# A change to a kernel

A Trainium2 kernel in raw Bass. Each change is traced through the code before it is run; then its result is given, and at the end why.

## The inputs

From the reference program:

~~~python
D_MODEL = 1024
BATCH = 1
SEQ = 512
DEPTH = 2
CTX_LEN = 256
GRID_W = 64
N_EVEN = (DEPTH + 1) // 2
N_ODD = DEPTH // 2
EPS = 1e-6
N_MOD = 6
D_FF = 4 * D_MODEL
C_HYENA = D_MODEL // 2
HYENA_ORDER = 2
HYENA_SHORT_W = 3
N_BANDS = 16
FILTER_EMB = 1 + 2 * N_BANDS
FILTER_HIDDEN = 64
DECAY_MIN = math.log(100.0) / 1.5
DECAY_MAX = math.log(100.0) / 0.3
DIFF_HEAD_DIM = 64
DIFF_V_DIM = 2 * DIFF_HEAD_DIM
DIFF_HEADS = (D_MODEL // 2) // DIFF_V_DIM
C_DIFF = DIFF_HEADS * DIFF_V_DIM
QK_WIDTH = DIFF_HEADS * 2 * DIFF_HEAD_DIM
HY_WIDTH = 3 * C_HYENA
D_EVEN_IN = HY_WIDTH + 2 * QK_WIDTH + C_DIFF
EVEN_SPLITS = (HY_WIDTH, HY_WIDTH + QK_WIDTH, HY_WIDTH + 2 * QK_WIDTH)
KV_START = HY_WIDTH + QK_WIDTH
ROPE_AXIS = DIFF_HEAD_DIM // 2
ROPE_BASE = 10000.0
Q_BLOCK = 128
D_RNN = 1280
RG_BLOCKS = 16
RG_BS = D_RNN // RG_BLOCKS
RG_CONV_W = 4
RG_CONV_LEFT = 2
RG_C = 8.0
kernel_name = 'hybrid_hyena_diffattn_rglru_dit'
~~~

The reference program's inputs, by name, type and shape:

~~~text
x: float32 [1, 512, 1024]
c: float32 [1, 1024]
ctx: float32 [1, 256, 1024]
c_ctx: float32 [1024]
ada_w: float32 [2, 1024, 6144]
ada_b: float32 [2, 6144]
norm1_g: float32 [2, 1024]
norm2_g: float32 [2, 1024]
mlp_w1: float32 [2, 1024, 4096]
mlp_w2: float32 [2, 4096, 1024]
final_g: float32 [1024]
ev_w_in: float32 [1, 1024, 3072]
ev_w_out: float32 [1, 1024, 1024]
hy_short_w: float32 [1, 3, 1536]
hy_short_b: float32 [1, 1536]
hy_f_w1: float32 [1, 33, 64]
hy_f_b1: float32 [1, 64]
hy_f_w2: float32 [1, 64, 64]
hy_f_b2: float32 [1, 64]
hy_f_w3: float32 [1, 64, 2048]
hy_f_b3: float32 [1, 2048]
hy_f_freq: float32 [1, 64]
hy_f_decay: float32 [1, 2, 2, 512]
hy_bias: float32 [1, 2, 512]
df_lq1: float32 [1, 64]
df_lk1: float32 [1, 64]
df_lq2: float32 [1, 64]
df_lk2: float32 [1, 64]
df_subln_g: float32 [1, 128]
od_w_in: float32 [1, 1024, 2560]
od_w_out: float32 [1, 1280, 1024]
rg_conv_w: float32 [1, 4, 1280]
rg_conv_b: float32 [1, 1280]
rg_wa: float32 [1, 2, 16, 80, 80]
rg_ba: float32 [1, 2, 1280]
rg_wx: float32 [1, 2, 16, 80, 80]
rg_bx: float32 [1, 2, 1280]
rg_lam: float32 [1, 2, 1280]
~~~

## The kernel

This version passes the check below. Parts that the changes do not touch are left out, as marked.

~~~python
import math
from contextlib import ExitStack
import numpy as np
import concourse.bass as bass
from concourse import mybir
F32 = mybir.dt.float32
F32R = mybir.dt.float32r
ALU = mybir.AluOpType
ACT = mybir.ActivationFunctionType
AX = mybir.AxisListType
P = 128
D = 1024
KT = D // P
LAT, CTX = 512, 256
TOK = LAT + CTX
TT = TOK // P
LT, CT = LAT // P, CTX // P
EPS = 1e-6
CH = 512
CHT = CH // P
HEADS = 4
HD = 64
DFF = 4096
DR = 1280
RT = DR // P
RB = 80
NCHUNK = 4
WCOLS = 256
RING = 4
LAM_INIT = 0.8 - 0.6 * math.exp(-0.3 * 0)
ADA_BLOCKS = 6 * D // WCOLS
# ... lines 32 to 40 left out
U_EVIN = 0
U_EVOUT = U_EVIN + 24
U_MLP0 = U_EVOUT + 8
U_ODIN = U_MLP0 + 64
U_ODOUT = U_ODIN + 20
U_MLP1 = U_ODOUT + 8
ADA_PER_CHUNK = ADA_BLOCKS // NCHUNK
ADA_LOAD = (1, 4, 6, 8, 12, 14)
ADA_AFTER = (1, 3, 5, 9, 11, 13)
TILES = {}
# ... lines 51 to 54 left out
    TILES[_name] = len(_order)
# ... lines 56 to 58 left out
    TILES[_name] = len(_order)
# ... lines 60 to 71 left out
FREED = []
# ... lines 73 to 82 left out
COL = {}
# ... lines 84 to 88 left out
CHUNK_T = 5
RECTS = []
PAIRS = []
# ... lines 92 to 101 left out
NP_ = len(PAIRS)
GATE_TILES = [(ch, d, m) for ch in range(2) for d in range(2) for m in range(CHUNK_T)]
# ... lines 104 to 133 left out
def backbone(nc, A, out):
    C = {n: A[n] for n in A if n.startswith("k_")}
    with ExitStack() as ctx:
        def sb(name, shape, at=ctx, dt=F32):
            return at.enter_context(nc.sbuf_tensor(name, shape, dt))
        def sem(name):
            return ctx.enter_context(nc.semaphore(name))
        XT = sb("XT", [P, KT, TOK])
        ring = sb("ring", [P, RING, KT * WCOLS])
        ident = sb("ident", [P, P])
        ones = sb("ones", [P, P])
# ... lines 145 to 148 left out
        rs = sb("rs", [P, TOK])
        tmpA = sb("tmpA", [P, 2, TOK])
        tmpB = sb("tmpB", [P, 2, TOK])
# ... lines 152 to 155 left out
        M = ctx.enter_context(nc.psum_tensor("M", [P, 4, 512], F32))
        Mf = M[:, :, :].rearrange("p a b -> p (a b)")
        with ExitStack() as s:
# ... lines 159 to 170 left out
            decay = sb("decay", [P, 2048], s)
            hyb = sb("hyb", [1, 1024], s)
# ... lines 173 to 179 stand in the diff
            with ExitStack() as s2:
                xin = sb("xin", [P, TT, D], s2)
            with ExitStack() as s2:
                hsum = sb("hsum", [P, TT, CH], s2)
                hdif = sb("hdif", [P, TT, CH], s2)
        with ExitStack() as s:
            vt = sb("vt", [P, TT, CH], s)
            qk = sb("qk", [P, 8, TOK], s)
            V = sb("V", [P, TT, CH], s)
            with ExitStack() as s2:
                xn = sb("xn", [P, 2, KT, TOK], s2, F32R)
# ... lines 191 to 195 left out
            with ExitStack() as s2:
                osb = sb("osb", [P, HEADS, TOK], s2)
                E = sb("E", [P, 4, TOK], s2)
                Am = sb("Am", [P, 2, TOK], s2)
                aT = sb("aT", [P, TT, TOK], s2)
                mx = sb("mx", [P, 48], s2)
# ... lines 202 to 207 stand in the diff
            con_ctx = sb("con_ctx", [P, 2, CT, CTX], s)
            KR = 2
# ... lines 210 to 213 left out
            Z = sb("Z", [P, 4, TOK], s)
            sb("keep_stats", [P, 4 * 48], s)
            x12 = sb("x12", [P, 8, TOK], s)
        with ExitStack() as s:
            mixr = sb("mixr", [P, 2, KT, TOK], s, F32R)
            sb("keep_osb2", [P, HEADS, TOK], s)
            ws_o = sb("ws_o", [P, 2, 2, KT * P], s, F32R)
        with ExitStack() as s:
            xm = sb("xm", [P, 2, KT, TOK], s, F32R)
            hT = sb("hT", [P, 2, 8, TOK], s, F32R)
            ws_m = sb("ws_m", [P, 2, 2, KT * P], s, F32R)
            araw = sb("araw", [P, KT * WCOLS], s)
            aacc1 = sb("aacc1", [P, 2, WCOLS], s)
        with ExitStack() as s:
            gel = sb("gel", [P, RT, LAT], s)
            xc = sb("xc", [P, RT, TOK], s)
            with ExitStack() as s2:
                xo = sb("xo", [P, 2, KT, TOK], s2, F32R)
                ws_d = sb("ws_d", [P, 2, 2, KT * P], s2, F32R)
# ... lines 233 to 240 left out
        with ExitStack() as s:
            sb("keep_gel", [P, RT, LAT], s)
            gelr = sb("gelr", [P, 2, RT, LAT], s, F32R)
            ws_g = sb("ws_g", [P, 2, 2, RT * P], s, F32R)
        with ExitStack() as s:
            xf = sb("xf", [P, KT, LAT], s)
# ... lines 247 to 260 left out
        wgd = nc.dram_tensor("wgd", (2, P, 2, 2, NP_, P), F32, kind="Internal").ap()
        x12d = nc.dram_tensor("x12d", (8, P, TOK), F32, kind="Internal").ap()
        w_in = [sem(f"w_in{i}") for i in range(RING)]
        wh_ready = sem("wh_ready")
        wl_ready = sem("wl_ready")
        ada_used = [sem("ada_used_dve"), sem("ada_used_pe")]
# ... lines 267 to 271 left out
        ada1_summed = sem("ada1_summed")
        y_full = sem("y_full")
# ... lines 274 to 279 stand in the diff
        h2_ready = sem("h2_ready")
        mix_hi = sem("mix_hi")
        mix_lo = sem("mix_lo")
        ss_copied = sem("ss_copied")
        acc_full = sem("acc_full")
        acc_free = {"a": sem("acc_free_act"), "d": sem("acc_free_dve")}
# ... lines 286 to 297 left out
        mod_ready = sem("mod_ready")
        hid_mm = sem("hid_mm")
        hid_arg = sem("hid_arg")
        hid_act = sem("hid_act")
# ... lines 302 to 306 left out
        kst_ready = sem("kst_ready")
        kst_out = [sem(f"kst_out{i}") for i in range(KS)]
        sq_ready = sem("sq_ready")
        ss_full = sem("ss_full")
        ms_ready = sem("ms_ready")
        rms_ready = sem("rms_ready")
# ... lines 313 to 319 left out
        rope_done = sem("rope_done")
# ... lines 321 to 344 left out
        wg_zero = sem("wg_zero")
        wg_built = sem("wg_built")
# ... lines 347 to 354 left out
        hh_ready = sem("hh_ready")
# ... lines 356 to 363 left out
        def col(name, m=0):
            i, at, _ = COL[name]
            return cols[:, i, at + m:at + m + 1]
# ... lines 367 to 372 stand in the diff
        @block.sync
        def _(sp):
            def load_block(b, src, i=None, per=0):
                old = b - RING
                if old >= B_EVIN:
                    need = LAST_UNIT[old] + 1
                    sp.wait_ge(wl_ready, need if i is None else i * per + need)
                elif old >= 0:
                    sp.wait_ge(ada_used[old % 2], old // 2 + 1)
                _, kt, n = src.shape
                dst = ring[:, b % RING, 0:kt * n].rearrange("p (k n) -> p k n", k=kt)
# ... lines 384 to 441 left out
            def mlp_stream(b0, layer):
# ... lines 443 to 447 left out
                with sp.Fori(0, NCHUNK) as i:
                    for j in range(4):
                        load_block(b0 + j, w1c[bass.ds(i * 4 + j, 1)].rearrange("c p k n -> p (c k) n"), i, 16)
                    for j in range(4):
                        src = w2c[bass.ds(i, 1)].rearrange("c p k n -> p (c k) n")[:, :, j * WCOLS:(j + 1) * WCOLS]
# ... lines 453 to 470 left out
        def _(pe):
            def claim(n, i=None, per=0):
                if n >= 2:
                    by, k = FREED[n - 2]
                    pe.wait_ge(acc_free[by], k if i is None else i * per + k)
            def arrived(b):
                pe.wait_ge(w_in[b % RING], 16 * (b // RING + 1))
            def split(u, i=None, per=0):
                pe.wait_ge(wl_ready, u + 1 if i is None else i * per + u + 1)
            def project(n, u, rhs, kt=KT, both=True, ready=None):
                s = n % 2
# ... lines 482 to 488 stand in the diff
                                             start=(k == 0 and x == 0), stop=(k == kt - 1 and x == 2))
                return last
# ... lines 491 to 497 left out
            for k in range(KT):
                claim(k)
# ... lines 500 to 505 stand in the diff
                last = pe.matmul(Mf[0:64, a:z], fw1[:, :], feats[:, a:z], start=True, stop=True)
            last.then_inc(hid_mm, 1)
            pe.wait_ge(hid_act, 1)
# ... lines 509 to 511 left out
            def ada_columns(j, src, i=None):
                for m in range(2):
                    for c in range(2):
                        at = 4 * j + 2 * m + c
                        if i is not None:
                            at = i * (4 * ADA_PER_CHUNK) + at
# ... lines 518 to 520 left out
            def ada_pair(x):
# ... lines 522 to 528 left out
                last.then_inc(ada_used[1], 1)
            def ada_finish(x):
                pe.wait_ge(arow_ready, x + 1)
                for m in range(2):
                    at = 4 * (2 * x + 1) + 2 * m
                    last = pe.transpose(M[:, 3, at:at + 2], arow[0:2, m * P:(m + 1) * P], ident[0:2, 0:2])
                last.then_inc(arow_turned, 1)
# ... lines 536 to 541 stand in the diff
            for o in range(2):
                for t in range(TT):
# ... lines 544 to 546 left out
                    for f in range(2):
                        c0 = (2 * o + f) * CH
# ... lines 549 to 552 left out
                for tab, nt, t0 in ((fil_lat, LT, 0), (fil_ctx, CT, LT)):
                    for m in range(nt):
                        for part, src in ((0, hsum), (1, hdif)):
                            claim(kn)
                            for t in range(nt):
                                last = pe.matmul(acc[:, kn % 2, 0:CH], tab[:, part, t, m * P:(m + 1) * P],
                                                 src[:, t0 + t, :], start=(t == 0), stop=(t == nt - 1))
                            last.then_inc(acc_full, 1)
                            if part == 0:
                                ada_pair((kn - TILES["khat"]) // 2)
# ... lines 563 to 576 stand in the diff
                        pe.wait_ge(vt_ready, n0 + t - 1)
                    for c in range(CHT):
                        last = pe.transpose(M[:, t % 2, c * P:(c + 1) * P], src[:, c, t * P:(t + 1) * P], ident[:, :])
                    last.then_inc(vt_full, 1)
            def swapped(j):
                pe.wait_ge(qk_ready, j + 1)
                if j >= 2:
                    pe.wait_ge(rope_done, j - 1)
                pe.matmul(M[:, j % 2, :], swap[:, :], qk[:, j, 0:LAT], start=True, stop=True).then_inc(swap_full, 1)
            for j in range(24):
# ... lines 587 to 593 stand in the diff
                    to_time_major(stg, 0)
                if j == 9:
                    pe.wait_ge(acc_free["a"], FREED[TILES["v"] + 3][1])
# ... lines 597 to 654 left out
            for o in range(2):
# ... lines 656 to 667 left out
                for c in range(CHT):
# ... lines 669 to 676 left out
                    last.then_inc(acc_full, 1)
                if o == 0:
                    pe.wait_ge(acc_free["d"], FREED[TILES["inv0"] + 3][1])
                    to_time_major(Z, 2 * TT)
            for j in range(KT):
# ... lines 682 to 688 stand in the diff
                ada = 0
                with pe.Fori(0, NCHUNK) as i:
# ... lines 691 to 714 stand in the diff
            for ch in range(2):
                pe.wait_ge(ld_wg, 16 * (ch + 1))
                for d in range(2):
                    for m in range(CHUNK_T):
                        mine = [p for p, (c, _) in enumerate(PAIRS) if c == m]
                        for g in range(2):
# ... lines 721 to 726 left out
                            last.then_inc(acc_full, 1)
                            n += 1
            for j in range(KT):
# ... lines 730 to 741 stand in the diff
                claim(n)
                for k in range(KT):
                    last = pe.transpose(acc[:, n % 2, k * P:(k + 1) * P], xf[:, k, t * P:(t + 1) * P], ident[:, :])
                last.then_inc(acc_full, 1)
        @block.scalar
        def _(act):
            chain = [0]
            def link(ins):
                chain[0] += 1
                ins.then_inc(act_chain, 1)
                act.wait_ge(act_chain, chain[0])
            def full(n, i=None, per=0):
                act.wait_ge(acc_full, n + 1 if i is None else i * per + n + 1)
# ... lines 755 to 757 left out
            for k in range(KT):
                full(k)
                act.activation(XT[:, k, :], acc[:, k % 2, 0:TOK], ACT.Copy).then_inc(acc_free["a"], 1)
            for i in range(2):
# ... lines 762 to 767 stand in the diff
            act.activation(lams[:, 0:2], lams[:, 0:2], ACT.Exp).then_inc(lam_exp, 1)
            def hi_unit(u, i=None, per=0):
                b, raw = unit_raw(u)
                w = unit_ws(u)
                kt = RT if w is ws_g else KT
                k = 16 * (b // RING + 1)
                act.wait_ge(w_in[b % RING], k if i is None else i * 32 + k)
# ... lines 775 to 780 left out
            for o in range(2):
# ... lines 782 to 788 left out
                for m in range(12):
# ... lines 790 to 793 left out
                    act.activation(kst[:, kn % KS, :], acc[:, n % 2, 0:CH], ACT.Copy,
                                   scale=1.0 / (LAT if m < 8 else CTX)).then_inc(kst_ready, 1)
                    act.wait_ge(kst_ready, kn + 1)
                    act.sem_inc(acc_free["a"], 1)
                    if m % 2 == 0:
                        x = kn // 2
                        act.wait_ge(ada_used[1], x + 1)
                        if x >= 1:
# ... lines 802 to 818 stand in the diff
                        act.activation(dst[:, k, 0:w], tmpA[:, k % 2, 0:w], ACT.Copy, scale=col("final", k)
                                       ).then_inc(hi_ready, 1)
                        continue
                    for c, a, z in lat_ctx(both):
                        last = act.activation(dst[:, 0, k, a:z], tmpA[:, k % 2, a:z], ACT.Identity,
                                              scale=sc_n[:, layer, which, k, c:c + 1],
                                              bias=mods[:, layer, shift + k, c:c + 1])
                    last.then_inc(hi_ready, 1)
            for i in range(KS):
                act.wait_ge(kst_out[i], 16 * (24 // KS))
            act.wait_ge(h_sumdif, 2 * TT)
            act.wait_ge(mod_ready, 1)
# ... lines 831 to 837 stand in the diff
                    act.activation(dst[:, t, :], M[:, t % 2, :], ACT.Copy).then_inc(vt_ready, 1)
            for j in range(24):
                n = TILES["hyv"] + j
# ... lines 841 to 908 left out
            def mlp(n0, r0, both):
                w = TOK if both else LAT
                u0 = U_MLP0 if both else U_MLP1
                with act.Fori(0, NCHUNK) as i:
                    hi_unit(u0, i)
                    hi_unit(u0 + 1, i)
                    for j in range(8):
                        full(n0 + j, i, 16)
                        if j >= 2:
                            act.wait_ge(h2_ready, i * 8 + r0 + j - 1)
                        act.activation(tmpA[:, j % 2, 0:w], acc[:, (n0 + j) % 2, 0:w], ACT.Relu).then_inc(rl_ready, 1)
                        act.wait_ge(rl_ready, i * 8 + r0 + j + 1)
                        act.sem_inc(acc_free["a"], 1)
                        act.activation(hT[:, 0, j, 0:w], tmpA[:, j % 2, 0:w], ACT.Square).then_inc(h_ready, 1)
# ... lines 923 to 936 stand in the diff
                if j < RT:
                    act.activation(gel[:, j, :], acc[:, n % 2, 0:LAT], ACT.Gelu_apprx_tanh
                                   ).then_inc(acc_free["a"], 1)
                else:
                    act.activation(xc[:, j - RT, :], acc[:, n % 2, 0:TOK], ACT.Identity,
                                   scale=col("conv_w", RT + j), bias=col("conv_b", j - RT)).then_inc(u_mid, 1)
# ... lines 943 to 945 left out
            for group in GROUPS:
                for ch, d, m in group:
                    x = GATE_TILES.index((ch, d, m))
                    v = d * RT + CHUNK_T * ch + m
                    if x >= CHUNK_T:
                        act.wait_ge(hh_ready, x - CHUNK_T + 1)
                    for dst, bias in ((Rg, 0), (Ig, 1)):
                        full(n)
# ... lines 954 to 963 stand in the diff
                    if x >= 2:
                        act.wait_ge(bsq_ready, x - 1)
# ... lines 966 to 969 left out
                for ch, d, m in group:
                    x = GATE_TILES.index((ch, d, m))
                    act.wait_ge(bsq_ready, x + 1)
# ... lines 973 to 989 stand in the diff
                if t >= 2:
                    act.wait_ge(ot_sent[t % 2], 16 * (t // 2))
                act.activation(ot[:, t % 2, :], acc[:, n % 2, :], ACT.Copy).then_inc(out_ready, 1)
                act.wait_ge(out_ready, t + 1)
                act.sem_inc(acc_free["a"], 1)
        @block.vector
        def _(dve):
            chain = [0]
            def link(ins):
                chain[0] += 1
                ins.then_inc(dve_chain, 1)
                dve.wait_ge(dve_chain, chain[0])
            def full(n, i=None, per=0):
                dve.wait_ge(acc_full, n + 1 if i is None else i * per + n + 1)
# ... lines 1004 to 1006 left out
            for i in range(3):
                n = sum(x[1] for x in ROWS[i])
# ... lines 1009 to 1014 stand in the diff
            C3 = float(np.float32(2 * math.pi - C1 - C2))
            PI = float(np.nextafter(np.float32(math.pi), np.float32(0)))
            dve.wait_ge(ld_fil, 16 * 13)
# ... lines 1018 to 1023 stand in the diff
                link(dve.tensor_scalar(kk, kk, MAGIC, None, ALU.subtract))
# ... lines 1025 to 1030 stand in the diff
            link(dve.tensor_scalar(spl[:, 2, :], spl[:, 1, :], 2.0, None, ALU.add))
            link(dve.reciprocal(spl[:, 3, :], spl[:, 2, :]))
            link(dve.tensor_tensor(spl[:, 1, :], spl[:, 1, :], spl[:, 3, :], ALU.mult))
# ... lines 1034 to 1055 left out
            def modulation(l):
                src = M[:, 3, 0:96].rearrange("p (m c) -> p m c", c=2)
# ... lines 1058 to 1065 left out
            def ada_products(w, dst, step, then):
                for k in range(KT):
                    for c in range(2):
                        src = w[:, k * WCOLS:(k + 1) * WCOLS]
# ... lines 1070 to 1078 left out
            for o in range(2):
# ... lines 1080 to 1096 left out
                for x in range(o * TT, (o + 1) * TT):
                    b = 2 * x
                    dve.wait_ge(w_in[b % RING], 16 * (b // RING + 1))
                    if x >= 1:
                        dve.wait_ge(ada_full, x)
# ... lines 1102 to 1126 stand in the diff
                    dve.wait_ge(xr_ready, i * KT + k + 1)
                    for c, a, z in lat_ctx(both):
                        last = dve.tensor_scalar(tmpB[:, k % 2, a:z], tmpA[:, k % 2, a:z],
# ... lines 1130 to 1139 stand in the diff
                todo = [(tap, a, z) for _, a, z in lat_ctx(True) for tap in range(width) if tap != left]
                for x, (tap, a, z) in enumerate(todo):
# ... lines 1142 to 1151 left out
                taps(TILES["hyv"] + j, stg[:, j % 4, :], tap + 1, "short_w", 12, tap, 1, 3)
# ... lines 1153 to 1224 left out
            def mlp(n0, layer, both):
                by, k = FREED[n0 - 1]
                w = TOK if both else LAT
                h0 = 32 * layer
                with dve.Fori(0, NCHUNK) as i:
                    dve.wait_ge(acc_free["d"], i * 8 + k)
                    ada = 0
# ... lines 1232 to 1239 stand in the diff
                                              ).then_inc(h_steps, 1)
                            dve.wait_ge(h_steps, step)
                            dve.tensor_tensor(hT[:, 1, j, 0:w], tmpB[:, j % 2, 0:w],
                                              hT[:, 0, j, 0:w].bitcast(F32), ALU.subtract).then_inc(h2_ready, 1)
                            dve.wait_ge(h2_ready, i * 8 + h0 + j + 1)
# ... lines 1245 to 1250 stand in the diff
                                dve.wait_ge(ada1_summed, i * ADA_PER_CHUNK + ada)
                            else:
                                dve.wait_ge(ada1_summed, i * ADA_PER_CHUNK)
                            base = ada * (KT - 1)
                            def step(ins, k, i=i, base=base):
                                ins.then_inc(ada_steps, 1)
                                dve.wait_ge(ada_steps, i * (ADA_PER_CHUNK * (KT - 1)) + base + k + 1)
                            ada_products(araw[:, :], aacc1, step, ada_sum)
                            dve.wait_ge(ada_sum, i * ADA_PER_CHUNK + ADA_BLOCKS // 2 + ada + 1)
# ... lines 1260 to 1274 stand in the diff
                for ch, d, m in group:
                    x = GATE_TILES.index((ch, d, m))
                    s = x % CHUNK_T
# ... lines 1278 to 1282 left out
                for ch, d, m in group:
# ... lines 1284 to 1289 left out
                    if d == 0:
# ... lines 1291 to 1294 left out
                        dve.wait_ge(hh_ready, x + 1)
                    else:
                        link(dve.tensor_tensor_scan(hctx[:, ::-1], Rg[:, s, LAT:TOK][:, ::-1],
                                                    Ig[:, s, LAT:TOK][:, ::-1], 0.0, ALU.mult, ALU.add))
                        link(dve.tensor_tensor_scan(Tg[:, s, 0:LAT][:, ::-1], Rg[:, s, 0:LAT][:, ::-1],
                                                    Ig[:, s, 0:LAT][:, ::-1], hctx[:, 0:1], ALU.mult, ALU.add))
                        dve.tensor_tensor(hs[:, m, :], hs[:, m, :], Tg[:, s, 0:LAT], ALU.add).then_inc(hh_ready, 1)
# ... lines 1302 to 1312 stand in the diff
                _, raw = unit_raw(u)
                w = unit_ws(u)
                kt = RT if w is ws_g else KT
                pool.wait_ge(wh_ready, u + 1 if i is None else i * 16 + u + 1)
                hi = w[:, u % 2, 0, 0:kt * P].rearrange("p (k n) -> p k n", k=kt)
                lo = w[:, u % 2, 1, 0:kt * P].rearrange("p (k n) -> p k n", k=kt)
# ... lines 1319 to 1355 stand in the diff
                                   ).then_inc(mix_lo, 1)
            for j in range(KT):
                lo_unit(U_EVOUT + j)
            lo_stream(1, xm)
            adas = A["ada_w"][1].rearrange("(k p) (c n) -> c p k n", p=P, n=WCOLS)
            with pool.Fori(0, NCHUNK) as i:
                for j in range(16):
                    lo_unit(U_MLP0 + j, i)
                    if j in ADA_LOAD:
                        x = ADA_LOAD.index(j)
                        pool.wait_ge(ada_used[0], i * ADA_PER_CHUNK + ADA_BLOCKS // 2 + x)
# ... lines 1367 to 1378 stand in the diff
            for j in range(KT):
                lo_unit(U_ODOUT + j)
            lo_stream(3, xm, both=False)
# ... lines 1382 to 1398 left out
~~~

## The check

Each version is built for the chip and then run in the instruction-level simulator with its race detector on. The run must end, and the outputs must be finite and agree with the reference within bounds. A version can fail by a data race, a semaphore race, a deadlock, NaN or inf, wrong values, a read of memory that it has not written, or a refusal by the build. The simulator fills memory that was never written with NaN and refuses most reads of bytes that still belong to an earlier tile.

## Change 1, to the kernel above

~~~diff
--- before.py
+++ after.py
@@ -173,7 +173,6 @@
             env = sb("env", [P, 1, 2, CH], s)
             he = sb("he", [P, 1, 2, CH], s)
             KS = 4
-            env0 = sb("env0", [P, NP_ * P], s)
             kst = sb("kst", [P, KS, CH], s)
             aacc0 = sb("aacc0", [P, 2, WCOLS], s)
             arow = sb("arow", [2, WCOLS], s)
@@ -202,6 +201,8 @@
                 nmx = sb("nmx", [P, 48], s2)
                 sm = sb("sm", [P, 48], s2)
                 rec = sb("rec", [P, 48], s2)
+                sb("keep_x12", [P, 8, TOK], s2)
+                zero = sb("zero", [P, NP_ * P], s2)
         with ExitStack() as s:
             sb("keep_vt", [P, TT, CH], s)
             con_lat = sb("con_lat", [P, 2, LT, LAT], s)
@@ -274,6 +275,9 @@
         hi_ready = sem("hi_ready")
         hl_ready = sem("hl_ready")
         sq_added = sem("sq_added")
+        sq_mul = sem("sq_mul")
+        lo_dve = sem("lo_dve")
+        mlo_dve = sem("mlo_dve")
         x_out = [sem(f"x_out{i}") for i in range(4)]
         ld_x12 = sem("ld_x12")
         v_turned = sem("v_turned")
@@ -367,6 +371,10 @@
         def colrange(name, a, n):
             i, at, _ = COL[name]
             return cols[:, i, at + a:at + a + n]
+        def stream_ready(i, k):
+            return (hl_ready, 4 * i + k // 2 + 1) if k % 2 == 0 else (lo_dve, 4 * i + k // 2 + 1)
+        def mix_ready(i, k):
+            return (mix_lo, 4 * i + k // 2 + 1) if k % 2 == 0 else (mlo_dve, 4 * i + k // 2 + 1)
         def lat_ctx(both):
             return ((0, 0, LAT), (1, LAT, TOK)) if both else ((0, 0, LAT),)
         block = ctx.enter_context(nc.Block())
@@ -482,7 +490,7 @@
                 w = unit_ws(u)
                 for k in range(kt):
                     if ready is not None:
-                        pe.wait_ge(ready[0], ready[1](k))
+                        pe.wait_ge(*ready(k))
                     for _, a, z in lat_ctx(both):
                         for x, (hw, hx) in enumerate(((0, 0), (0, 1), (1, 0))):
                             last = pe.matmul(acc[:, s, a:z], w[:, u % 2, hw, k * P:(k + 1) * P], rhs[:, hx, k, a:z],
@@ -500,6 +508,11 @@
                 for t in range(TT):
                     last = pe.transpose(acc[:, k % 2, t * P:(t + 1) * P], xin[:, t, k * P:(k + 1) * P], ident[:, :])
                 last.then_inc(acc_full, 1)
+            def sum_squares(passes, both=True):
+                pe.wait_ge(sq_added, KT * passes)
+                for _, a, z in lat_ctx(both):
+                    last = pe.matmul(Mf[:, a:z], ones[:, :], rs[:, a:z], start=True, stop=True)
+                last.then_inc(ss_full, 1)
             pe.wait_ge(ld_fil, 16 * 13)
             pe.wait_ge(cols_ready, 1)
             for a, z in ((0, LAT), (LAT, TOK)):
@@ -536,6 +549,9 @@
                 pe.wait_ge(ada_sum, x + 1)
                 ada_columns(2 * x, aacc0).then_inc(ada_full, 1)
             pe.wait_ge(silu_ready, 1)
+            pe.wait_ge(hid_arg, 2)
+            sum_squares(1)
+            pe.wait_ge(ms_ready, 1)
             pe.wait_ge(hid_act, 2)
             pe.wait_ge(ones_set, 1)
             kn = TILES["khat"]
@@ -563,14 +579,6 @@
                             else:
                                 ada_finish((kn - TILES["khat"]) // 2)
                             kn += 1
-            def sum_squares(both=True):
-                norms[0] += 1
-                pe.wait_ge(sq_added, KT * norms[0])
-                for _, a, z in lat_ctx(both):
-                    last = pe.matmul(Mf[:, a:z], ones[:, :], rs[:, a:z], start=True, stop=True)
-                last.then_inc(ss_full, 1)
-            norms = [0]
-            sum_squares()
             def to_time_major(src, n0):
                 for t in range(TT):
                     if t >= 2:
@@ -587,7 +595,7 @@
                 n = TILES["hyv"] + j
                 split(U_EVIN + j)
                 claim(n)
-                project(n, U_EVIN + j, xn, ready=(hl_ready, lambda k: k + 1) if j == 0 else None
+                project(n, U_EVIN + j, xn, ready=(lambda k: stream_ready(0, k)) if j == 0 else None
                         ).then_inc(acc_full, 1)
                 if j == 5:
                     pe.wait_ge(acc_free["d"], FREED[TILES["hyv"] + 3][1])
@@ -682,7 +690,7 @@
                 n = TILES["wout"] + j
                 split(U_EVOUT + j)
                 claim(n)
-                project(n, U_EVOUT + j, mixr, ready=(mix_lo, lambda k: k + 1) if j == 0 else None
+                project(n, U_EVOUT + j, mixr, ready=(lambda k: mix_ready(0, k)) if j == 0 else None
                         ).then_inc(acc_full, 1)
             def mlp(u0, n0, layer, both):
                 h0 = 32 * layer
@@ -691,24 +699,22 @@
                     for j in range(16):
                         split(u0 + j, i, 16)
                         claim(n0 + j, i, 8)
-                        ready = (h2_ready, lambda k: i * 8 + h0 + k + 1) if j == 8 else None
+                        ready = (lambda k: (h2_ready, i * 8 + h0 + k + 1)) if j == 8 else None
+                        if j == 0:
+                            ready = lambda k: stream_ready(1 + 2 * layer, k)
                         project(n0 + j, u0 + j, xm if j < 8 else hT, both=both, ready=ready).then_inc(acc_full, 1)
                         if layer == 0 and j - 2 in ADA_AFTER:
                             pe.wait_ge(ada_sum, i * ADA_PER_CHUNK + ADA_BLOCKS // 2 + ada + 1)
                             ada_columns(ada, aacc1, i).then_inc(ada1_summed, 1)
                             ada += 1
-            def mlp_ready(n):
-                for k in range(KT):
-                    pe.wait_ge(hl_ready, n * KT + k + 1)
-            sum_squares()
-            mlp_ready(1)
+            sum_squares(2)
             mlp(U_MLP0, TILES["mlp0"], 0, True)
-            sum_squares()
+            sum_squares(6)
             for j in range(2 * RT):
                 n = TILES["g"] + j
                 split(U_ODIN + j)
                 claim(n)
-                project(n, U_ODIN + j, xo, both=(j >= RT), ready=(hl_ready, lambda k: 2 * KT + k + 1) if j == 0 else None
+                project(n, U_ODIN + j, xo, both=(j >= RT), ready=(lambda k: stream_ready(2, k)) if j == 0 else None
                         ).then_inc(acc_full, 1)
             pe.wait_ge(acc_free["d"], FREED[TILES["g"] + 2 * RT - 1][1])
             n = TILES["gates"]
@@ -730,12 +736,11 @@
                 n = TILES["odout"] + j
                 split(U_ODOUT + j)
                 claim(n)
-                project(n, U_ODOUT + j, gelr, kt=RT, both=False, ready=(mix_lo, lambda k: KT + k + 1) if j == 0 else None
+                project(n, U_ODOUT + j, gelr, kt=RT, both=False, ready=(lambda k: mix_ready(1, k)) if j == 0 else None
                         ).then_inc(acc_full, 1)
-            sum_squares(both=False)
-            mlp_ready(3)
+            sum_squares(7, both=False)
             mlp(U_MLP1, TILES["mlp1"], 1, False)
-            sum_squares(both=False)
+            sum_squares(11, both=False)
             pe.wait_ge(hi_ready, 5 * KT)
             for t in range(LT):
                 n = TILES["out"] + t
@@ -762,6 +767,9 @@
                 act.wait_ge(hid_arg, i + 1)
                 dst = hid[:, 0, :] if i == 0 else h2aug[0:64, :]
                 act.activation(dst, hid[:, 1, :], ACT.Sin).then_inc(hid_act, 1)
+                if i == 1:
+                    act.wait_ge(ms_ready, 1)
+                    act.activation(rs[:, :], rs[:, :], ACT.Sqrt).then_inc(rms_ready, 1)
             act.wait_ge(sp_in, 1)
             act.activation(spl[:, 1, :], spl[:, 0, :], ACT.Exp, scale=-1.0).then_inc(sp_exp, 1)
             act.wait_ge(lam_arg, 1)
@@ -802,17 +810,13 @@
                             act.wait_ge(arow_turned, x)
                         act.activation(arow[:, :], M[0:2, 2, 0:WCOLS], ACT.Copy).then_inc(arow_ready, 1)
                     kn += 1
-            def normalise(i, dst, layer, which, both=True, final=False):
+            def root(i, both=True):
+                w = TOK if both else LAT
+                act.wait_ge(ms_ready, i + 1)
+                act.activation(rs[:, 0:w], rs[:, 0:w], ACT.Sqrt).then_inc(rms_ready, 1)
+            def upper(i, dst, layer, which, both=True, final=False):
                 w = TOK if both else LAT
                 shift = 24 * which
-                for k in range(KT):
-                    if k >= 2 or i >= 1:
-                        act.wait_ge(sq_added, i * KT + k - 1)
-                    if k == 0 and i >= 1:
-                        act.wait_ge(hl_ready, i * KT)
-                    act.activation(tmpA[:, k % 2, 0:w], XT[:, k, 0:w], ACT.Square).then_inc(sq_ready, 1)
-                act.wait_ge(ms_ready, i + 1)
-                act.activation(rs[:, 0:w], rs[:, 0:w], ACT.Sqrt).then_inc(rms_ready, 1)
                 for k in range(KT):
                     act.wait_ge(xr_ready, i * KT + k + 1)
                     if final:
@@ -831,7 +835,7 @@
             act.wait_ge(acc_free["a"], FREED[TILES["khat"] + 23][1])
             hi_unit(U_EVIN)
             hi_unit(U_EVIN + 1)
-            normalise(0, xn, 0, 0)
+            upper(0, xn, 0, 0)
             def take_turned_channels(dst, n0):
                 for t in range(TT):
                     act.wait_ge(vt_full, n0 + t + 1)
@@ -923,14 +927,14 @@
                         hi_unit(u0 + j + 2, i)
                     for j in range(10, 16):
                         hi_unit(u0 + j, i)
-            act.wait_ge(acc_free["d"], FREED[TILES["wout"] + KT - 1][1])
-            normalise(1, xm, 0, 1)
+            root(1)
+            upper(1, xm, 0, 1)
             mlp(TILES["mlp0"], 0, True)
-            act.wait_ge(mod_ready, 2)
-            act.wait_ge(acc_free["d"], FREED[TILES["g"] - 1][1])
             hi_unit(U_ODIN)
             hi_unit(U_ODIN + 1)
-            normalise(2, xo, 1, 0)
+            root(2)
+            act.wait_ge(mod_ready, 2)
+            upper(2, xo, 1, 0)
             for j in range(2 * RT):
                 n = TILES["g"] + j
                 full(n)
@@ -954,10 +958,7 @@
                         act.activation(dst[:, x % CHUNK_T, :], acc[:, n % 2, 0:TOK], ACT.Tanh, scale=0.5,
                                        bias=gbias[:, bias, v:v + 1]).then_inc(acc_free["a"], 1)
                         n += 1
-                act.wait_ge(acc_free["a"], FREED[n - 1][1])
-                for ch, d, m in group:
-                    x = GATE_TILES.index((ch, d, m))
-                    v = d * RT + CHUNK_T * ch + m
+                    act.wait_ge(acc_free["a"], FREED[n - 1][1])
                     r = Rg[:, x % CHUNK_T, :]
                     act.activation(Tg[:, x % CHUNK_T, :], r, ACT.Tanh, scale=spl[:, 6, v:v + 1],
                                    bias=spl[:, 6, v:v + 1]).then_inc(tg_ready, 1)
@@ -973,17 +974,16 @@
                     act.activation(Tg[:, x % CHUNK_T, :], Tg[:, x % CHUNK_T, :], ACT.Sqrt, scale=0.25
                                    ).then_inc(b_root, 1)
             for k in range(RT):
-                if k == 0:
-                    act.wait_ge(hh_ready, 4 * CHUNK_T)
+                act.wait_ge(hh_ready, 4 * CHUNK_T)
                 act.wait_ge(yo_ready, RT)
                 act.activation(gelr[:, 0, k, :], gel[:, k, :], ACT.Copy).then_inc(mix_hi, 1)
             for j in range(KT):
                 hi_unit(U_ODOUT + j)
-            act.wait_ge(acc_free["d"], FREED[TILES["odout"] + KT - 1][1])
-            normalise(3, xm, 1, 1, both=False)
+            root(3, both=False)
+            upper(3, xm, 1, 1, both=False)
             mlp(TILES["mlp1"], 32, False)
-            act.wait_ge(acc_free["d"], FREED[TILES["out"] - 1][1])
-            normalise(4, xf, 1, 0, both=False, final=True)
+            root(4, both=False)
+            upper(4, xf, 1, 0, both=False, final=True)
             for t in range(LT):
                 n = TILES["out"] + t
                 full(n)
@@ -1009,6 +1009,28 @@
                 last = dve.tensor_copy(cols[:, i, 0:n], M[:, 0, i * P:i * P + n])
             last.then_inc(cols_ready, 1)
             dve.wait_ge(cols_ready, 1)
+            def squares(p, k, both=True, i=None):
+                w = TOK if both else LAT
+                def at(value, per):
+                    return value if i is None else i * per + value
+                if k == 0:
+                    if p:
+                        dve.wait_ge(sq_added, at(8 * p, 8))
+                    dve.tensor_tensor(rs[:, 0:w], XT[:, 0, 0:w], XT[:, 0, 0:w], ALU.mult).then_inc(sq_added, 1)
+                else:
+                    dve.tensor_tensor(tmpB[:, k % 2, 0:w], XT[:, k, 0:w], XT[:, k, 0:w], ALU.mult).then_inc(sq_mul, 1)
+                    dve.wait_ge(sq_mul, at(7 * p + k, 7))
+                    dve.wait_ge(sq_added, at(8 * p + k, 8))
+                    dve.tensor_tensor(rs[:, 0:w], rs[:, 0:w], tmpB[:, k % 2, 0:w], ALU.add).then_inc(sq_added, 1)
+            def root(i, both=True):
+                w = TOK if both else LAT
+                dve.wait_ge(ss_full, i + 1)
+                dve.tensor_scalar(rs[:, 0:w], Mf[:, 0:w], 1.0 / D, EPS, ALU.mult, ALU.add).then_inc(ms_ready, 1)
+                dve.wait_ge(rms_ready, i + 1)
+                link(dve.reciprocal(rs[:, 0:w], rs[:, 0:w]))
+            for k in range(KT):
+                dve.wait_ge(acc_free["a"], FREED[TILES["xt"] + k][1])
+                squares(0, k)
             MAGIC = 1.5 * 2.0 ** 23
             C1 = 6.28125
             C2 = float(np.float32(np.round((2 * math.pi - C1) * 2 ** 21) / 2 ** 21))
@@ -1018,6 +1040,8 @@
             link(dve.scalar_tensor_tensor(decay[:, :], decay[:, :], -1.0, decay[:, :], ALU.mult, ALU.max))
             for i in range(2):
                 dve.wait_ge(hid_mm, i + 1)
+                if i == 1:
+                    dve.wait_ge(hid_act, 1)
                 x, kk = hid[:, 1, :], hid[:, 2, :]
                 link(dve.tensor_scalar(x, Mf[0:64, 0:TOK], fvec[:, i:i + 1], fvec[:, 2:3], ALU.add, ALU.mult))
                 link(dve.tensor_scalar(kk, x, 1.0 / (2 * math.pi), MAGIC, ALU.mult, ALU.add))
@@ -1025,6 +1049,7 @@
                 for cc in (C1, C2, C3):
                     link(dve.scalar_tensor_tensor(x, kk, -cc, x, ALU.mult, ALU.add))
                 dve.tensor_scalar(x, x, PI, -PI, ALU.min, ALU.max).then_inc(hid_arg, 1)
+            root(0)
             lam = colrange("lam", 0, 20)
             dve.scalar_tensor_tensor(spl[:, 0, :], lam, -1.0, lam, ALU.mult, ALU.max).then_inc(sp_in, 1)
             dve.wait_ge(sp_exp, 1)
@@ -1102,25 +1127,19 @@
                     ada_products(ring[:, b % RING, :], aacc0, lambda ins, k: link(ins), ada_sum)
                     dve.wait_ge(ada_sum, x + 1)
                     dve.sem_inc(ada_used[0], 1)
-            def normalise(i, layer, which, both=True, final=False):
+            def lower(i, k, dst, both):
+                w = TOK if both else LAT
+                dve.wait_ge(hi_ready, i * KT + k + 1)
+                dve.tensor_tensor(dst[:, 1, k, 0:w], tmpB[:, k % 2, 0:w], dst[:, 0, k, 0:w].bitcast(F32),
+                                  ALU.subtract).then_inc(lo_dve, 1)
+            def stream(i, dst, layer, which, both=True, final=False):
                 w = TOK if both else LAT
                 shift = 24 * which
-                for k in range(KT):
-                    dve.wait_ge(sq_ready, i * KT + k + 1)
-                    if k == 0:
-                        dve.tensor_copy(rs[:, 0:w], tmpA[:, 0, 0:w]).then_inc(sq_added, 1)
-                    else:
-                        dve.wait_ge(sq_added, i * KT + k)
-                        dve.tensor_tensor(rs[:, 0:w], rs[:, 0:w], tmpA[:, k % 2, 0:w], ALU.add).then_inc(sq_added, 1)
-                dve.wait_ge(ss_full, i + 1)
-                dve.tensor_scalar(rs[:, 0:w], Mf[:, 0:w], 1.0 / D, EPS, ALU.mult, ALU.add).then_inc(ms_ready, 1)
-                dve.wait_ge(rms_ready, i + 1)
-                link(dve.reciprocal(rs[:, 0:w], rs[:, 0:w]))
                 for k in range(KT):
                     if k >= 2:
                         dve.wait_ge(hi_ready, i * KT + k - 1)
                         if not final:
-                            dve.wait_ge(hl_ready, i * KT + k - 1)
+                            dve.wait_ge(*stream_ready(i, k - 2))
                     dve.tensor_tensor(tmpA[:, k % 2, 0:w], XT[:, k, 0:w], rs[:, 0:w], ALU.mult).then_inc(xr_ready, 1)
                     if final:
                         continue
@@ -1130,10 +1149,17 @@
                                                  sc_n[:, layer, which, k, c:c + 1],
                                                  mods[:, layer, shift + k, c:c + 1], ALU.mult, ALU.add)
                     last.then_inc(y_full, 1)
+                    if k % 2:
+                        dve.wait_ge(y_full, i_full(i) + k + 1)
+                        lower(i, k, dst, both)
+            def i_full(i):
+                return i * KT
             dve.wait_ge(ada_full, TT * 2)
             modulation(0)
             dve.wait_ge(mod_ready, 1)
-            normalise(0, 0, 0)
+            dve.wait_ge(acc_full, TILES["hyv"])
+            dve.wait_ge(kst_ready, 24)
+            stream(0, xn, 0, 0)
             def taps(n, dst, mid, name, tiles, j, left, width):
                 full(n)
                 dve.wait_ge(u_mid, mid)
@@ -1232,8 +1258,9 @@
                     for j in range(16):
                         if j < 8:
                             dve.wait_ge(rl_ready, i * 8 + h0 + j + 1)
-                            if j >= 2 or layer == 0:
-                                dve.wait_ge(hl_ready, 2 * KT if layer == 0 else 4 * KT)
+                            dve.wait_ge(*stream_ready(1 + 2 * layer, KT - 2))
+                            dve.wait_ge(*stream_ready(1 + 2 * layer, KT - 1))
+                            dve.wait_ge(sq_added, i * 8 + 8 * (7 if layer else 2))
                             dve.wait_ge(h_ready, i * 8 + h0 + j + 1)
                             step = i * 16 + 2 * j + 1 + hsteps[0]
                             dve.tensor_tensor(tmpB[:, j % 2, 0:w], tmpA[:, j % 2, 0:w], tmpA[:, j % 2, 0:w], ALU.mult
@@ -1245,6 +1272,8 @@
                             dve.sem_inc(h_steps, 1)
                         else:
                             residual(n0 + j, j - 8, layer, 40, both, i)
+                            dve.wait_ge(acc_free["d"], i * 8 + FREED[n0 + j][1])
+                            squares(7 if layer else 2, j - 8, both, i)
                         if layer == 0 and j in ADA_AFTER:
                             dve.wait_ge(ada_in, i * (16 * ADA_PER_CHUNK) + 16 * (ada + 1))
                             if ada >= 1:
@@ -1260,15 +1289,26 @@
                             dve.sem_inc(ada_used[0], 1)
                             ada += 1
                 hsteps[0] += 64
+            def mix_lower(i, k, src, dst):
+                dve.wait_ge(mix_hi, 8 * i + k + 1)
+                dve.tensor_tensor(dst[:, 1, k, :], src, dst[:, 0, k, :].bitcast(F32), ALU.subtract
+                                  ).then_inc(mlo_dve, 1)
+            for k in range(1, KT, 2):
+                mix_lower(0, k, Z[:, k, :] if k < 4 else osb[:, k - 4, :], mixr)
             hsteps = [0]
             for m in range(KT):
                 residual(TILES["wout"] + m, m, 0, 16, True)
-            normalise(1, 0, 1)
+                dve.wait_ge(acc_free["d"], FREED[TILES["wout"] + m][1])
+                squares(1, m)
+            root(1)
+            dve.wait_ge(acc_full, TILES["wout"] + KT)
+            stream(1, xm, 0, 1)
             mlp(TILES["mlp0"], 0, True)
             dve.wait_ge(ada1_summed, ADA_BLOCKS)
             modulation(1)
             dve.wait_ge(mod_ready, 2)
-            normalise(2, 1, 0)
+            root(2)
+            stream(2, xo, 1, 0)
             for j in range(RT):
                 taps(TILES["x"] + j, xc[:, j, :], 12 + j + 1, "conv_w", RT, j, 2, 4)
             for group in GROUPS:
@@ -1302,11 +1342,18 @@
                         dve.wait_ge(hh_ready, x + 1)
                         dve.tensor_tensor(gel[:, t, :], gel[:, t, :], hs[:, m, :], ALU.mult).then_inc(yo_ready, 1)
                         dve.wait_ge(yo_ready, CHUNK_T * ch + m + 1)
+            for k in range(1, RT, 2):
+                mix_lower(1, k, gel[:, k, :], gelr)
             for m in range(KT):
                 residual(TILES["odout"] + m, m, 1, 16, False)
-            normalise(3, 1, 1, both=False)
+                dve.wait_ge(acc_free["d"], FREED[TILES["odout"] + m][1])
+                squares(6, m, both=False)
+            root(3, both=False)
+            dve.wait_ge(acc_full, TILES["odout"] + KT)
+            stream(3, xm, 1, 1, both=False)
             mlp(TILES["mlp1"], 1, False)
-            normalise(4, 1, 0, both=False, final=True)
+            root(4, both=False)
+            stream(4, xf, 1, 0, both=False, final=True)
         @block.gpsimd
         def _(pool):
             def lo_unit(u, i=None):
@@ -1319,37 +1366,38 @@
                 pool.tensor_tensor(lo, raw, hi.bitcast(F32), ALU.subtract).then_inc(wl_ready, 1)
             def lo_stream(i, dst, both=True):
                 w = TOK if both else LAT
-                for k in range(KT):
+                for k in range(0, KT, 2):
                     pool.wait_ge(hi_ready, i * KT + k + 1)
                     pool.wait_ge(y_full, i * KT + k + 1)
                     pool.tensor_tensor(dst[:, 1, k, 0:w], tmpB[:, k % 2, 0:w], dst[:, 0, k, 0:w].bitcast(F32),
                                        ALU.subtract).then_inc(hl_ready, 1)
-            pool.memset(env0[:, :], 0.0).then_inc(wg_zero, 1)
-            pool.wait_ge(wg_zero, 1)
-            for ch in range(2):
-                pool.dma_start(wgd[ch].rearrange("p d g n c -> p (d g n c)").rearrange("p (a b) -> p a b", a=4),
-                               env0[:, :].rearrange("p (a b) -> p a b", a=1).broadcast_to([P, 4, NP_ * P])
-                               ).then_inc(wg_built, 16)
-            pool.wait_ge(wg_built, 32)
             for n in range(24):
                 o, r = divmod(n, 12)
                 f, part = divmod(r, 2)
                 pool.wait_ge(kst_ready, n + 1)
                 pool.dma_start(khat[o, f, :, part, :], kst[:, n % KS, :]).then_inc(kst_out[n % KS], 16)
-                for x in range(n * 4 * len(RECTS) // 24, (n + 1) * 4 * len(RECTS) // 24):
-                    ch, g, x = x // (2 * len(RECTS)), x // len(RECTS) % 2, x % len(RECTS)
-                    b, r0, r1, c0, c1 = RECTS[x]
-                    w = (A["rg_wa"], A["rg_wx"])[g]
-                    p = PAIRS.index((c0 // P, r0 // P))
-                    src = w[0, :, 8 * ch + b, r0 - RB * b:r1 - RB * b, c0 - RB * b:c1 - RB * b]
-                    dst = wgd[ch, r0 % P:r0 % P + r1 - r0, :, g, p, c0 % P:c0 % P + c1 - c0]
-                    pool.dma_start(dst, src.rearrange("d r c -> r d c")).then_inc(wg_built, 16)
             lo_unit(U_EVIN)
             lo_unit(U_EVIN + 1)
             lo_stream(0, xn)
             for j in range(2, 24):
                 lo_unit(U_EVIN + j)
-            for k in range(KT):
+            pool.wait_ge(acc_full, TILES["qk"] + 8)
+            pool.wait_ge(rope_done, 8)
+            pool.memset(zero[:, :], 0.0).then_inc(wg_zero, 1)
+            pool.wait_ge(wg_zero, 1)
+            for ch in range(2):
+                pool.dma_start(wgd[ch].rearrange("p d g n c -> p (d g n c)").rearrange("p (a b) -> p a b", a=4),
+                               zero[:, :].rearrange("p (a b) -> p a b", a=1).broadcast_to([P, 4, NP_ * P])
+                               ).then_inc(wg_built, 16)
+            pool.wait_ge(wg_built, 32)
+            for ch in range(2):
+                for g, w in enumerate((A["rg_wa"], A["rg_wx"])):
+                    for b, r0, r1, c0, c1 in RECTS:
+                        p = PAIRS.index((c0 // P, r0 // P))
+                        src = w[0, :, 8 * ch + b, r0 - RB * b:r1 - RB * b, c0 - RB * b:c1 - RB * b]
+                        dst = wgd[ch, r0 % P:r0 % P + r1 - r0, :, g, p, c0 % P:c0 % P + c1 - c0]
+                        pool.dma_start(dst, src.rearrange("d r c -> r d c")).then_inc(wg_built, 16)
+            for k in range(0, KT, 2):
                 pool.wait_ge(mix_hi, k + 1)
                 src = Z[:, k, :] if k < 4 else osb[:, k - 4, :]
                 pool.tensor_tensor(mixr[:, 1, k, :], src, mixr[:, 0, k, :].bitcast(F32), ALU.subtract
@@ -1367,12 +1415,13 @@
                         pool.dma_start(araw[:, :].rearrange("p (k n) -> p k n", k=KT),
                                        adas[bass.ds(i * ADA_PER_CHUNK + x, 1)].rearrange("c p k n -> p (c k) n")
                                        ).then_inc(ada_in, 16)
+            pool.wait_ge(wl_ready, U_ODIN)
             lo_unit(U_ODIN)
             lo_unit(U_ODIN + 1)
             lo_stream(2, xo)
             for j in range(2, 2 * RT):
                 lo_unit(U_ODIN + j)
-            for k in range(RT):
+            for k in range(0, RT, 2):
                 pool.wait_ge(mix_hi, KT + k + 1)
                 pool.tensor_tensor(gelr[:, 1, k, :], gel[:, k, :], gelr[:, 0, k, :].bitcast(F32), ALU.subtract
                                    ).then_inc(mix_lo, 1)
~~~

### Trace

1. Hunks in order.
- `env0` is removed from the first scope. `zero` (plus filler `keep_x12`) is added to the attention scope.
- New semaphores are `sq_mul`, `lo_dve` and `mlo_dve`, with helpers `stream_ready` and `mix_ready`.
- TensorE: `project` takes a function of k that gives a pair. `sum_squares` moves before the filter matmuls with explicit pass counts. `mlp_ready` is gone and j == 0 waits per k.
- ScalarE: the first Sqrt of `rs` moves up. `normalise` becomes `root` and `upper`. Waits on `acc_free["d"]` after wout, mlp0, odout and mlp1 are dropped. The gate Tanh moves into the first loop.
- VectorE: `squares`, `root`, `lower`, `stream` and `mix_lower` are new, over `rs`, `tmpA`, `tmpB`, `xn`/`xm`/`xo`, `mixr` and `gelr`.
- GpSimd: the low parts cover even k only, the `wgd` build moves, and `pool.wait_ge(wl_ready, U_ODIN)` is added.

2. Counts of `sq_added`. Passes are 0 (start), 1 (wout), 2..5 (mlp0), 6 (odout) and 7..10 (mlp1). `sum_squares(1)`, `(2)`, `(6)`, `(7)`, `(11)` wait 8, 16, 48, 56, 88. Chunk i=2, k=3 of mlp0 waits `sq_mul` at 14+14+3=31. Before it lie 4 passes of 7 (28) and 3 in this pass, which is 31. All match.

3. Split low parts. For stream 0, even k gives `hl_ready` 1..4 and odd k gives `lo_dve` 1..4. Stream 3 gives 13..16 on both. In `mix_ready(1, k)` with RT = 10, k=0 needs `mix_lo` 5 and k=8 needs 9. GpSimd increments 4 + 5 = 9 times. k=9 needs `mlo_dve` 9, and VectorE gives 4 + 5. These close.

4. Does `stream` deadlock at odd k? At k=1 it issues `xr_ready` and `y_full`, waits `y_full` 2, then `lower` waits `hi_ready` 2. ScalarE's `upper` needs only `xr_ready` 2, already issued. At k=2 the loop waits `hi_ready` 1 and `hl_ready` 1 (GpSimd k=0). At k=7 it waits `lo_dve` 3, given at k=5. No cycle.

5. Early norm. TensorE waits `hid_arg` 2, so VectorE has read banks 0 and 1 of M before `sum_squares(1)` overwrites them, and `ms_ready` 1 is waited before the next use. ScalarE waits `ms_ready` 1 only after its second Sin. TensorE now reads `ones` before `pe.wait_ge(ones_set, 1)`, and waits `silu_ready` before feeding `ss_full`. The lines that produce `ones` and silu are left out. If either comes from ScalarE or VectorE ahead of the norm, the order holds; otherwise it would be stale data or a cycle. That stays undecided.

6. Reuse of `tmpB` and `rs` in the MLP. In mlp0 each j < 8 waits both last `stream_ready` values and `sq_added` at i*8+16, reached by the previous chunk's eighth square (in chunk 0, by the wout pass's). `squares` runs after `dve.wait_ge(acc_free["d"], i * 8 + FREED[n0 + j][1])`, so `XT` is landed. This closes.

7. Overlays by the streams. For stream 1, `dve.wait_ge(acc_full, TILES["wout"] + KT)` precedes `xr_ready`, and `upper` needs `xr_ready`, so `xm` is written after TensorE left `mixr`. Stream 3 has the same wait for odout. Stream 2 follows VectorE's own mlp0 residuals, which need the last `acc_full`. This closes for x operands.

8. Weight units at the end of mlp0. Before, `act.wait_ge(acc_free["d"], FREED[TILES["g"] - 1][1])` stood ahead of `hi_unit(U_ODIN)`. Now `hi_unit(U_ODIN)` and `hi_unit(U_ODIN + 1)` follow `mlp(...)` directly. `ws_m` and `ws_d` share a base but not an offset. Is the buffer free?
- MLP scope: `xm` 0..49152, `hT` 49152..98304, `ws_m` 98304..114688, `araw` 114688..122880.
- Odd scope: `gel` 20480, `xc` 30720, `xo` 49152, so `ws_d` is 100352..116736.
- U_ODIN = 24+8+64 = 96. The last MLP unit, 95, is in `ws_m` slot 1: hi 106496..110592, lo 110592..114688.
- Unit 96 is in `ws_d` slot 0: hi 100352..104448, lo 104448..108544.

9. The lo half of unit 96 covers 106496..108544, the first 2048 bytes of unit 95's hi half. TensorE reads those bytes in j = 15 of the last chunk. The GpSimd write waits `wl_ready` 96 and `wh_ready` 97. The first says only that unit 95 has been split, not multiplied. The second says ScalarE wrote hi 96. Whatever the two-slot rule in the left-out part of `hi_unit` is, its natural meaning is that unit 94 was consumed, which frees slot 0 of `ws_m` alone. Nothing printed orders the lo write after TensorE's matmul of unit 95.

10. Could timing forbid it? Unit 95's matmul starts only after `wl_ready` 96, the same event that frees GpSimd. With hi 96 ready, GpSimd writes while TensorE streams its many matmuls of unit 95. The Trainium skill (architecture page) states that engines run in parallel unless a semaphore orders them, so this is a true overlap.

11. Second place. Unit 97's lo half is 112640..116736 and reaches 2048 bytes into `araw`. VectorE reads `araw` in the last `ada_products` at j = 13, after residual 13. TensorE can finish unit 95 once tile 13 is freed, before those products end. The new GpSimd wait does not mention `ada_used` either, so this is likely a second race. The removed wait covered TensorE's last reads, since the last residual needs the last `acc_full`. It also came after the j = 13 products on VectorE.

12. Remaining places. For `ws_g`, units start after `mix_hi` work that waits `hh_ready` and `yo_ready`. The mlp1 units come after `upper(3)`, which is gated by odout's `acc_full`. In the gate loop `act.wait_ge(acc_free["a"], FREED[n - 1][1])` lands Rg before its Tanh. `zero` is written after `acc_full` through qk and `rope_done` 8. The space total cannot be formed from the printed lines.

13. Weighing. Counts and stream handshakes close. The dropped ScalarE wait leaves GpSimd's write of unit 96 lo unordered against TensorE's read of unit 95 hi, on shifted overlapping buffers, with `araw` as a second case. A stricter rule in the left-out lines of `hi_unit` could close it. The forecast is a data race at the mlp0 to odd-input transition.

Verdict before the run: it fails with a data race (chance of passing: 21 in 100).

### Result

The version failed with a data race.

~~~text
RaceCondition: Single-core race (core 0)
WRITE(ws_d) without proper synchronization with prior op READ(ws_m) which is PE instruction #5476, but this WRITE is only synchronized with PE instructions through #5471.
Prior Instruction I-4173 :  PE Matmult out=[dt.float32@acc_set+1536:[[2048, 128], [1, 256]]] in=[dt.float32r@hT_set+6656:[[12288, 128], [1, 256]], dt.float32r@ws_m_set+2048:[[4096, 128], [1, 128]]] start_tensor_calc=False stop_tensor_calc=False tile_size=(128, 128) tile_position=(0, 0) 
Current Instruction I-10899 :  PL TensorTensor wait:S[wh_ready]>=97 out=[dt.float32r@ws_d_set+1024:[[4096, 128], [1, 1024]]] in=[dt.float32@ring_set:[[8192, 128], [256, 8], [1, 128]], dt.float32@ws_d_set:[[4096, 128], [1, 1024]]] op=AluOpType.subtract  update:S[wl_ready]++1
~~~

## Trying a fix

Steps 8 and 9 found this. `ws_d_set+1024` is unit 96's low half, written after `wh_ready` 97. `ws_m_set+2048` is unit 95's upper half, read by PE #5476, while GpSimd is ordered only through #5471. A repair must order that write after the last mlp0 tile and, per step 11, after the `araw` products.

~~~diff
--- before.py
+++ after.py
@@ -1417,4 +1417,6 @@
                                        ).then_inc(ada_in, 16)
             pool.wait_ge(wl_ready, U_ODIN)
+            pool.wait_ge(acc_full, TILES["g"])
+            pool.wait_ge(ada_used[0], ADA_BLOCKS // 2 + ADA_BLOCKS)
             lo_unit(U_ODIN)
             lo_unit(U_ODIN + 1)
~~~

`acc_full` at `TILES["g"]` means that TensorE finished unit 95, and its next increment needs `wl_ready` 97, so it follows this wait. `ada_used[0]` ends at 12 + 24 = 36, after the last `araw` read. Neither event needs a later GpSimd instruction, so no cycle appears, and no space is added. The upper halves still rest on the left-out wait in `hi_unit`, and the gate, odout and mlp1 parts have not yet been reached. Those are the remaining risk. Chance of passing: 77 in 100.

The patched version passed the check.

The run confirms that the two waits clear the reported race and that the later phases also pass in the simulator; the patched version was not run on a chip. The patch cures the fault. It gives up the low-half split of unit 96 under unit 95's matmuls, while ScalarE keeps its earlier start. No run tested the `ada_used[0]` wait alone. Unit 96 does not reach `araw` and unit 97 does, so it could stand after `lo_unit(U_ODIN)`. The sentence before the patch that orders "that write" after the `araw` products therefore holds for unit 97's lower half, not for unit 96's, which ends at 108544.

## Why change 1 failed

The deciding rule is in the message: a write to shared bytes must be synchronized with the earlier engine's last read of them. A count that says weights were split does not say that they were multiplied. Before the change, ScalarE's wait on `acc_free["d"]` stood ahead of `hi_unit(U_ODIN)`; it followed the last mlp0 residual, and GpSimd inherited that order through `wh_ready`.

A chip would be at risk too: the Trainium skill (architecture page) says unsynced concurrent access to the same memory is a real hazard, and the write replaces weights still in use. Not run on a chip.

The trace in hindsight. The forecast of the trace was right. Steps 8 and 9 decided it: the shifted bases, then the missing order. Step 9 rested on a guess about the left-out part of `hi_unit`, and the message bears out that this part did not cover the matmul it names. Step 5 left `ones_set` and silu open; the patched version leaves those lines as they are and passes. Step 11 named a likely second race on `araw`; no run shows it, and the patched version orders that write too, with its wait for 36.

To carry over. When a change removes a wait between two scopes that share SBUF, lay out both scopes in bytes and check every engine's first write into each slot of the new buffers, since a slot counter may protect the old slot of the same number only, and the new slot may lie on other bytes.
